# A change to a kernel

A Trainium2 kernel in raw Bass. Each change is traced through the code before it is run; then its result is given, and at the end why.

## The inputs

From the reference program:

~~~python
D_MODEL = 1024
BATCH = 1
SEQ = 1024
DEPTH = 2
EPS_RMS = 1e-6
EPS_LN = 1e-5
CONV_K = 4
CHUNK = 128
SSD_HEADS = 16
SSD_HEAD_DIM = 64
D_SSD = SSD_HEADS * SSD_HEAD_DIM
SSD_GROUPS = 2
SSD_STATE = 64
XBC = D_SSD + 2 * SSD_GROUPS * SSD_STATE
SGU_GROUPS = 8
SGU_CH = 128
D_SGU = SGU_GROUPS * SGU_CH
IN_COLS = D_SSD + XBC + SSD_HEADS + 2 * D_SGU
MIX_OUT = D_SSD + D_SGU
LRU_WIDTH = D_MODEL
LRU_HEADS = 8
LRU_BW = LRU_WIDTH // LRU_HEADS
LRU_C = 8.0
MOE_GROUPS = 4
EXPERTS_PER_GROUP = 8
N_EXPERTS = MOE_GROUPS * EXPERTS_PER_GROUP
TOP_K = 2
D_EXPERT = 512
DISPATCH_BLOCK = 128
N_EVEN = (DEPTH + 1) // 2
N_ODD = DEPTH // 2
kernel_name = "hybrid_ssd_sgu_rglru_hmoe"
~~~

The reference program's inputs, by name, type and shape:

~~~text
x: float32 [1, 1024, 1024]
norm_mix: float32 [2, 1024]
norm_ffn: float32 [2, 1024]
norm_final: float32 [1024]
ev_w_in: float32 [1, 1024, 4368]
ev_conv_w: float32 [1, 4, 1280]
ev_conv_b: float32 [1, 1280]
ev_dt_bias: float32 [1, 16]
ev_a_log: float32 [1, 16]
ev_d_skip: float32 [1, 16]
ev_ssd_norm: float32 [1, 1024]
ev_ln_v_g: float32 [1, 1024]
ev_ln_v_b: float32 [1, 1024]
ev_spatial_w: float32 [1, 8, 128, 128]
ev_spatial_b: float32 [1, 8, 128]
ev_w_out: float32 [1, 2048, 1024]
od_w_in: float32 [1, 1024, 2048]
od_conv_w: float32 [1, 4, 1024]
od_conv_b: float32 [1, 1024]
od_w_a: float32 [1, 8, 128, 128]
od_b_a: float32 [1, 1024]
od_w_i: float32 [1, 8, 128, 128]
od_b_i: float32 [1, 1024]
od_lam: float32 [1, 1024]
od_w_out: float32 [1, 1024, 1024]
moe_w_group: float32 [2, 1024, 4]
moe_b_group: float32 [2, 4]
moe_w_expert: float32 [2, 1024, 32]
moe_b_expert: float32 [2, 32]
moe_w1: float32 [2, 32, 1024, 512]
moe_w3: float32 [2, 32, 1024, 512]
moe_w2: float32 [2, 32, 512, 1024]
~~~

## The kernel

This version passes the check below. Parts that the changes do not touch are left out, as marked.

~~~python
from contextlib import ExitStack
import numpy as np
import concourse.bass as bass
from concourse import mybir
F32 = mybir.dt.float32
F32R = mybir.dt.float32r
BF16 = mybir.dt.bfloat16
I32 = mybir.dt.int32
U32 = mybir.dt.uint32
ALU = mybir.AluOpType
ACT = mybir.ActivationFunctionType
AX = mybir.AxisListType.X
P = 128
T = 1024
D = 1024
MT = T // P
KD = D // P
H = 16
HP = 64
SG = 2
# ... lines 21 to 23 left out
XBC0, DT0, U0, V0 = 1024, 2304, 2320, 3344
XTILES = 10
NE, EG, GE = 32, 4, 8
F = 512
LRU_C = 8.0
BLK = 128
OVF = (2 * T) // BLK - 1
YROWS = (NE + OVF) * BLK
EPS_RMS, EPS_LN = 1e-6, 1e-5
BIG = 1e30
# ... lines 34 to 47 stand in the diff
NORM_MIX0, LN_G, LN_B, SSD_NORM, NORM_FFN0, NORM_MIX1, NORM_FFN1, NORM_FINAL = range(8)
class Chain:
    def __init__(self, eng, sem):
        self.eng, self.sem, self.n = eng, sem, 0
# ... lines 52 to 56 left out
    def step(self, ins):
        self.add(ins)
        self.wait()
def trunk(nc, A, out):
    with ExitStack() as ctx:
        base = (nc.sbuf_base + 63) // 64 * 64
        place = [base]
# ... lines 64 to 68 left out
        def at(name, shape, dtype, offset):
            return nc.alloc_sbuf_tensor_at(name, shape, dtype, offset=offset)
        def sem(name):
            return ctx.enter_context(nc.semaphore(name))
        r_at = region(65536)
        r_raw = region(16384)
        r_whi = region(32768)
        r_wlo = region(32768)
        r_v = region(32768)
        ATH = at("act_t_hi", [P, KD, T], F32R, r_at)
        ATL = at("act_t_lo", [P, KD, T], F32R, r_at + 32768)
        WRAW = at("w_raw", [P, 2, 4, 512], F32, r_raw)
        WHI = at("w_hi", [P, 4, 4, 512], F32R, r_whi)
        WLO = at("w_lo", [P, 4, 4, 512], F32R, r_wlo)
        V = at("wide", [P, MT, D], F32, r_v)
# ... lines 84 to 91 left out
        SIL = at("moe_silu", [P, F], F32, r_v + 28672)
# ... lines 93 to 106 stand in the diff
        CONST = small("const", [P, 5 * P + 64])
        IDENT, UINC, USTR, IOTA, ONES = (CONST[:, P * i:P * (i + 1)] for i in range(5))
# ... lines 109 to 112 left out
        IDENTB, NEGB = CBF[:, 0:P], CBF[:, P:2 * P]
# ... lines 114 to 120 stand in the diff
        RSTD = small("rstd", [P, 56])
# ... lines 122 to 138 left out
        UT = [scratch("uz", f"t{i}", [P, 512]) for i in range(2)]
# ... lines 140 to 143 left out
        BCT = [scratch("ssd", n, [P, T]) for n in ("bt", "ct")]
        DT = scratch("ssd", "dt", [P, MT, H])
        ADT = scratch("ssd", "adt", [P, MT, H])
        CACC = [scratch("ssd", f"conv{i}", [P, T]) for i in range(2)]
        o_c = plans["ssd"] - 8192 + r_s
# ... lines 149 to 157 stand in the diff
        LOG = scratch("moe", "logits", [P, MT, EG + NE])
# ... lines 159 to 183 left out
        XRC = [scratch("lru", "xr", [P, T]), GAM[1]]
# ... lines 185 to 189 left out
        OXG = at("ovf_xg", [P, D], F32, r_v + 8192)
# ... lines 191 to 193 left out
        OGT = at("ovf_gt", [P, 4, P], F32, r_v + 20480)
# ... lines 195 to 201 stand in the diff
        HD = nc.dram_tensor("scratch_h", [T, D], F32).ap()
        YB = nc.dram_tensor("scratch_yb", [YROWS, D], F32).ap()
# ... lines 204 to 210 stand in the diff
        step_mm, step_use = sem("step_products"), sem("step_consumed")
        n_sq, n_ms, n_rstd, n_h = sem("norm_sq"), sem("norm_ms"), sem("norm_rstd"), sem("norm_h")
# ... lines 213 to 220 stand in the diff
        zero_st = sem("zeros_stored")
        r_mm, r_log = sem("router_products"), sem("router_logits")
        m_hi, m_lo, m_unit = sem("moe_hi"), sem("moe_lo"), sem("moe_unit_used")
        m_xtr, m_xhi, m_xlo = sem("moe_x_turned"), sem("moe_x_hi"), sem("moe_x_lo")
        m_silu, m_gmul, m_gtr = sem("moe_silu"), sem("moe_gated"), sem("moe_g_turned")
        m_ghi, m_glo, m_yev = sem("moe_g_hi"), sem("moe_g_lo"), sem("moe_y_out_of_psum")
# ... lines 227 to 240 left out
        dve_chain = Chain(nc.vector, dve_ch)
        def finished(eng, k):
            eng.drain().then_inc(phase_s, 1)
            eng.wait_ge(phase_s, 4 * k)
        def rows(t, m):
            return t[m * P:(m + 1) * P, :]
# ... lines 247 to 253 stand in the diff
            nc.scalar.activation(h, x, ACT.Square, accum_out=SS[:, q:q + 1]).then_inc(n_sq, 1)
        def dve_mean(dve, q):
            dve.wait_ge(n_sq, sq_index(q))
            nc.vector.tensor_scalar(MS[:, q:q + 1], SS[:, q:q + 1], 1.0 / D, EPS_RMS, ALU.mult, ALU.add).then_inc(n_ms, 1)
# ... lines 258 to 260 left out
        def dve_scale(dve, q, x, h, gain):
            dve.wait_ge(n_rstd, q + 1)
            nc.vector.scalar_tensor_tensor(out=h, in0=x, scalar=RSTD[:, q:q + 1], in1=gain, op0=ALU.mult,
                                           op1=ALU.mult).then_inc(n_h, 1)
# ... lines 265 to 277 left out
        def act_turn_hi(act, ti, m):
            for hb in range(2):
                act.wait_ge(n_tr, 2 * ti + hb + 1)
                nc.scalar.activation(ATH[:, 4 * hb:4 * hb + 4, m * P:(m + 1) * P],
                                     PS[:, 6 + hb, :].rearrange("p (c t) -> p c t", c=4), ACT.Copy).then_inc(n_hi, 1)
        def dve_turn_lo(dve, ti, m):
            for hb in range(2):
                dve.wait_ge(n_hi, 2 * ti + hb + 1)
# ... lines 286 to 299 stand in the diff
            w = SLICES[s][3]
            for h in range(2):
                act.wait_ge(raw_in[h], mixer_raw(s))
                if s >= 2:
                    act.wait_ge(pass_done, s - 1)
                nc.scalar.activation(WHI[:, 2 * (s % 2) + h, :, 0:w], WRAW[:, h, :, 0:w], ACT.Copy).then_inc(w_hi_done, 1)
        def dve_split(dve, s):
            w = SLICES[s][3]
            for h in range(2):
                dve.wait_ge(w_hi_done, 2 * s + h + 1)
                slot = 2 * (s % 2) + h
                nc.vector.tensor_tensor(WLO[:, slot, :, 0:w], WRAW[:, h, :, 0:w], WHI[:, slot, :, 0:w].bitcast(F32),
                                        ALU.subtract).then_inc(w_lo_done, 1)
        def three(o, lh, ll, rh, rl, first, last):
            nc.tensor.matmul(o, lh, rh, start=first, stop=False)
            nc.tensor.matmul(o, lh, rl, start=False, stop=False)
            return nc.tensor.matmul(o, ll, rh, start=False, stop=last)
        def pe_token_step(pe, s, m, u, u0):
            if m == 0:
                pe.wait_ge(w_lo_done, 2 * s + 2)
            if u - u0 >= 4:
                pe.wait_ge(step_use, u - 3)
            bank = (u - u0) % 4
            for k in range(KD):
                slot, c = 2 * (s % 2) + k // 4, k % 4
                mm = three(PS[:, bank, :], ATH[:, k, m * P:(m + 1) * P], ATL[:, k, m * P:(m + 1) * P],
                           WHI[:, slot, c, :], WLO[:, slot, c, :], k == 0, k == KD - 1)
            mm.then_inc(step_mm, 1)
        def pe_pass_end(s):
            nc.tensor.drain().then_inc(pass_done, 1)
        def pe_chan_step(pe, s, j, u, u0):
# ... lines 331 to 335 left out
            for nh in range(2):
                for k in range(KD):
                    slot, c = 2 * (s % 2) + k // 4, k % 4
# ... lines 339 to 344 left out
        def head_bc(t, m, n):
            return t[:, m, :].unsqueeze(2).to_broadcast([P, H, n])
# ... lines 347 to 380 left out
        def dve_phase0(dve):
# ... lines 382 to 390 left out
            dve.wait_ge(p_tok, 1)
            nc.vector.tensor_copy(COLV[:], PS[:, 5, 0:CV_N])
            dve.wait_ge(const_in, 16)
            nc.vector.tensor_copy(IDENTB, IDENT)
            nc.vector.tensor_scalar(NEGB, UINC, -1.0, BIG, ALU.add, ALU.mult)
        def pool_phase0(pool):
# ... lines 397 to 408 stand in the diff
                pe.wait_ge(n_h, m + 1)
                pe_turn(pe, m, HTILE[m % 2])
            pe.wait_ge(vec_in, 16 * VEC_DMAS)
            nc.tensor.transpose(PS[:, 5, 0:CV_N], V[0:CV_N, 0, 0:P], IDENT[0:CV_N, 0:CV_N]).then_inc(p_tok, 1)
# ... lines 413 to 478 left out
        def pe_spatial(pe, m):
            pe.wait_ge(n_h, Q_LN + m + 1)
            for hb in range(2):
                pe.wait_ge(d_tok, 2 + 2 * (m - 1) + hb + 1 if m else 2)
                for g in range(4):
                    mm = nc.tensor.matmul(PS[:, 4 + hb, g * P:(g + 1) * P], WSPT[:, 4 * hb + g, :],
                                          V[:, m, (4 * hb + g) * P:(4 * hb + g + 1) * P], start=True, stop=True)
                mm.then_inc(p_tok, 1)
# ... lines 487 to 493 stand in the diff
            for n in range(2):
                act_split(act, S_U + n + 1)
                for m in range(MT):
                    u = U_U + 8 * n + m
                    act.wait_ge(step_mm, u + 1)
# ... lines 499 to 510 left out
        def pool_phase2(pool):
            for n in range(2):
                for m in range(MT):
                    pool.wait_ge(d_tok, D_U + 8 * n + m + 1)
                    pool.dma_start(rows(YG, m)[:, n * 512:(n + 1) * 512], V[:, m, n * 512:(n + 1) * 512])\
                        .then_inc(tile_st[0], 16)
            pool.wait_ge(tile_st[0], 16 * 16)
        def pe_phase2(pe):
            for n in range(2):
# ... lines 520 to 564 stand in the diff
                    continue
# ... lines 566 to 568 left out
                acc = BCT[j] if j < 2 else CACC[j % 2]
                act.wait_ge(step_mm, U_X + j + 1)
                if j >= 5:
                    act.wait_ge(p_tok, P_X + 1 + 2 * (j - 4))
                nc.scalar.activation(acc[:], two_banks(2 * (j % 2)), ACT.Identity, bias=COLV[:, CV_CB + t:CV_CB + t + 1],
# ... lines 574 to 579 stand in the diff
            return A_X + (2 * j + 2 if j < 2 else 6 if j == 3 else 2 * j + 2)
        def act_softplus(act):
            act.wait_ge(d_tok, D_X + 1)
            nc.scalar.activation(SP2, SP1, ACT.Exp, scale=-1.0).then_inc(a_tok, 1)
            nc.scalar.activation(HROW[:, 1, :], HROW[:, 1, :], ACT.Exp).then_inc(a_tok, 1)
        def log1p_of(ch, u, z, w):
# ... lines 586 to 592 left out
                ch.step(nc.vector.tensor_scalar(u, u, 2.0 / c, None, ALU.add))
# ... lines 594 to 605 stand in the diff
                    dve.wait_ge(p_tok, P_X + 1)
                    ch.step(nc.vector.tensor_tensor(DT[:], PS[:, 4, 0:MT * H].rearrange("p (m h) -> p m h", m=MT),
                                                    HROW[:, 0, :].unsqueeze(1).to_broadcast([P, MT, H]), ALU.add))
                    dt = DT[:].rearrange("p m h -> p (m h)")
                    nc.vector.scalar_tensor_tensor(out=SP1, in0=dt, scalar=-1.0, in1=dt, op0=ALU.mult, op1=ALU.max).then_inc(d_tok, 1)
# ... lines 611 to 621 left out
                src = two_banks(2 * (j % 2))
                for tap in (2, 1, 0):
                    sh = 3 - tap
                    w = COLV[:, CV_CW + 10 * tap + t:CV_CW + 10 * tap + t + 1]
                    ins = nc.vector.scalar_tensor_tensor(out=acc[:, sh:], in0=src[:, :T - sh], scalar=w, in1=acc[:, sh:],
# ... lines 627 to 629 left out
                    else:
# ... lines 631 to 642 stand in the diff
            pe.wait_ge(step_use, U_X + 1)
            for nh in range(2):
                for k in range(KD):
                    slot, c = k // 4, k % 4
# ... lines 647 to 650 left out
            for j in range(3, 12):
# ... lines 652 to 661 left out
                if j >= 4:
                    i = j - 1
                    pe.wait_ge(a_tok, a_count(i))
                    for hb in range(2):
                        if i == 3:
                            pe.wait_ge(d_tok, D_X + 1)
                        else:
                            pe.wait_ge(d_tok, D_X + 1 + 2 * (i - 4) + hb + 1)
                        for q in range(4):
                            m = 4 * hb + q
# ... lines 672 to 711 stand in the diff
                                              start=True, stop=True)
# ... lines 713 to 735 stand in the diff
            act.wait_ge(d_tok, D_S + 1)
            for t in (ECL, ECS):
# ... lines 738 to 751 stand in the diff
            dve.wait_ge(gain_in[1], 32)
            dve.wait_ge(p_tok, P_S + 1)
            ch.add(nc.vector.memset(STATE[:], 0.0))
            ch.add(nc.vector.tensor_copy(CSC[:].rearrange("p m h -> p (m h)"), PS[:, 0, 0:P]))
            ch.add(nc.vector.tensor_copy(ECL[:].rearrange("p m h -> p (m h)"), PS[:, 1, 0:P]))
            ch.wait()
            ch.step(nc.vector.tensor_copy(ECS[:], CSC[:]))
            nc.vector.tensor_tensor(DEC[:], ECL[:], CSC[:], ALU.subtract).then_inc(d_tok, 1)
# ... lines 760 to 766 stand in the diff
                xs = V[:, m, :].rearrange("p (h n) -> p h n", h=H)
# ... lines 768 to 805 stand in the diff
                pool_rstd(pool, Q_SSD + m)
        def sp_router_w(sp, layer):
            if layer:
                sp.wait_ge(r_mm, 8)
            sp.dma_start(WR[:, :, 0:EG], A["moe_w_group"][layer].rearrange("(c p) g -> p c g", p=P)).then_inc(wr_in, 16)
            sp.dma_start(WR[:, :, EG:], A["moe_w_expert"][layer].rearrange("(c p) g -> p c g", p=P)).then_inc(wr_in, 16)
        def sp_residual(sp, layer, n):
            src = A["x"][0] if layer == 0 else X2
            for m in range(MT):
                j = 8 * n + m
                if j >= 2:
                    sp.wait_ge(step_use, (U_O if layer else U_A) + j - 1)
                sp.dma_start(RES[m % 2][:], rows(src, m)[:, n * 512:(n + 1) * 512]).then_inc(res_in[m % 2], 16)
        def res_count(layer, j):
# ... lines 820 to 846 stand in the diff
                pe.wait_ge(n_lo, 2 * (T_SGU + m) + 2)
                pe_token_step(pe, 11, m, U_A + 16 + m, U_A)
            pe_pass_end(11)
            pe_last_pass(pe, 0, 12, U_A + 24, U_A)
# ... lines 851 to 914 left out
        def act_phase6(act):
            act_split(act, 10)
            act_split(act, 11)
            for m in range(MT):
                act.wait_ge(step_mm, U_A + 8 + m + 1)
                act_turn_hi(act, T_SGU + m, m)
            act_split(act, 12)
            act_last_pass(act, 0, U_A + 24)
        def dve_phase6(dve):
# ... lines 924 to 940 left out
        def pool_phase6(pool):
            pool_last_pass(pool, 0, U_A + 24)
# ... lines 943 to 950 left out
        def pe_route(pe, layer):
            pe.wait_ge(d_tok, D_R[layer] + 2)
            for i in range(MT - 1):
                nc.tensor.matmul(PS[:, 0, (i + 1) * NE:MT * NE].rearrange("p (m e) -> p m e", e=NE), ONES,
                                 MM[:, i, :].unsqueeze(1).to_broadcast([P, MT - 1 - i, NE]), start=(i == 0), stop=False,
                                 skip_group_check=True)
            nc.tensor.matmul(PS[:, 0, 0:MT * NE], USTR, MM[:].rearrange("p m e -> p (m e)"), start=False, stop=True,
                             skip_group_check=True)
# ... lines 959 to 1236 left out
            def step(i, par):
                e = 2 * i + par if isinstance(i, int) else NE
                lo(i, par, 0)
                lo(i, par, 1)
                if e >= 1:
                    gate(i, par)
                x_lo(i, par)
                lo(i, par, 2)
                lo(i, par, 3)
                if e >= 1:
                    g_lo(i, par)
                    lo(i, par, 4)
                    lo(i, par, 5)
# ... lines 1250 to 1307 left out
        def pool_ovf(pool, layer):
            def body(s):
                pool.wait_ge(o_v[layer], s * 6 + (OV_B + 2))
                pool.sem_inc(gather_go, 1)
                pool.indirect_dma_start(out=OXG[:], out_offset=None, in_=HD[:, :],
                                        in_offset=bass.IndirectOffsetOnAxis(ap=OIDX[:, 0:1], axis=0)).then_inc(o_xg[layer], 16)
                pool.wait_ge(o_yst[layer], s * 16 + 16)
            ovf_loop(pool, body)
# ... lines 1316 to 1344 left out
        def act_ovf(act, layer):
            def body(s):
                act.wait_ge(o_p[layer], s * 5 + (OP_B + 3))
                nc.scalar.activation(OSIL[:], PS[:, 0, :], ACT.Silu).then_inc(o_a[layer], 1)
            ovf_loop(act, body)
        def dve_ovf(dve, layer):
# ... lines 1351 to 1451 left out
        def lru_n(t, i):
# ... lines 1453 to 1459 stand in the diff
                sp_slice(sp, s)
# ... lines 1461 to 1522 left out
        def dve_phase11(dve):
# ... lines 1524 to 1533 left out
            for j in range(2 * KD + 1):
                if j in (4, 8, 12):
                    dve_split(dve, S_I + 1 + j // 4)
                if KD <= j < 2 * KD:
                    t = j - KD
                    dve.wait_ge(l_a, ident_n(t))
                    src, acc = two_banks(2 * (j % 2)), XRC[t % 2]
# ... lines 1541 to 1549 left out
                if j > KD:
# ... lines 1551 to 1553 left out
                    dve.wait_ge(step_use, U_I + KD + t + 1)
# ... lines 1555 to 1557 left out
                    ch.step(nc.vector.tensor_tensor(ig, ig, th, ALU.mult))
# ... lines 1559 to 1565 stand in the diff
        def pe_phase12(pe):
            pe.wait_ge(l_lo, KD)
            for m in range(MT):
                pe_token_step(pe, S_O, m, U_O + m, U_O)
            pe_pass_end(S_O)
            pe_last_pass(pe, 1, S_O + 1, U_O + 8, U_O)
        def act_phase12(act):
            for k in range(KD):
                nc.scalar.activation(ATH[:, k, :], V[:, k, :], ACT.Copy).then_inc(l_hi, 1)
            act_split(act, S_O + 1)
            act_last_pass(act, 1, U_O + 8)
        def dve_phase12(dve):
            for k in range(KD):
                dve.wait_ge(l_hi, k + 1)
                nc.vector.tensor_tensor(ATL[:, k, :], V[:, k, :], ATH[:, k, :].bitcast(F32), ALU.subtract).then_inc(l_lo, 1)
            for m in range(MT):
                if m == 1:
                    dve_split(dve, S_O + 1)
                dve_add_res(dve, 1, m, 0, U_O + m, U_O)
            dve_last_pass(dve, 1, U_O + 8, lambda m: dve_add_res(dve, 1, m, 1, U_O + 8 + m, U_O))
        def pool_phase12(pool):
            pool_last_pass(pool, 1, U_O + 8)
        @block.sync
        def _(sp):
# ... lines 1590 to 1596 stand in the diff
            for layer in range(2):
                if layer:
# ... lines 1599 to 1610 stand in the diff
            act_phase0(act)
            finished(act, 1)
            act_phase1(act)
# ... lines 1614 to 1642 stand in the diff
            finished(dve, 1)
            dve_phase1(dve)
# ... lines 1645 to 1673 stand in the diff
            finished(pool, 1)
            pool_phase1(pool)
# ... lines 1676 to 1701 stand in the diff
            finished(pe, 1)
            pe_phase1(pe)
# ... lines 1704 to 1732 stand in the diff
    c[:, 0:P] = np.eye(P)
# ... lines 1734 to 1756 left out
~~~

## The check

Each version is built for the chip and then run in the instruction-level simulator with its race detector on. The run must end, and the outputs must be finite and agree with the reference within bounds. A version can fail by a data race, a semaphore race, a deadlock, NaN or inf, wrong values, a read of memory that it has not written, or a refusal by the build. The simulator fills memory that was never written with NaN and refuses most reads of bytes that still belong to an earlier tile.

## Change 1, to the kernel above

~~~diff
--- before.py
+++ after.py
@@ -34,14 +34,14 @@
 SLICES = (
     [("ev_w_in", 0, V0, 512), ("ev_w_in", 0, V0 + 512, 512),
      ("ev_w_in", 0, U0, 512), ("ev_w_in", 0, U0 + 512, 512),
+     ("ev_w_in", 0, XBC0 + 1024, 272), ("ev_w_in", 0, XBC0, 512), ("ev_w_in", 0, XBC0 + 512, 512),
      ("ev_w_in", 0, 0, 512), ("ev_w_in", 0, 512, 512),
-     ("ev_w_in", 0, XBC0 + 1024, 272), ("ev_w_in", 0, XBC0, 512), ("ev_w_in", 0, XBC0 + 512, 512),
      ("ev_w_out", 0, 0, 512), ("ev_w_out", 0, 512, 512),
      ("ev_w_out", 1024, 0, 512), ("ev_w_out", 1024, 512, 512)]
     + [("od_w_in", 0, c, 512) for c in (0, 512, 1024, 1536)]
     + [("od_w_out", 0, 0, 512), ("od_w_out", 0, 512, 512)]
 )
-S_V, S_U, S_Z, S_X2, S_X0, S_A, S_B, S_I, S_O = 0, 2, 4, 6, 7, 9, 11, 13, 17
+S_V, S_U, S_X2, S_X0, S_Z, S_A, S_I, S_O = 0, 2, 4, 5, 7, 9, 13, 17
 N_SL0 = 13
 CV_CW, CV_CB, CV_SB = 0, 40, 50
 CV_OW, CV_OB, CV_BA, CV_BI, CV_LAM, CV_N = 58, 90, 98, 106, 114, 122
@@ -93,14 +93,8 @@
         GAT = at("moe_gated", [P, F], F32, r_v + 30720)
         CX = [at(f"comb_x{i}", [P, D], F32, r_v + 4096 * i) for i in range(4)]
         CY = [at(f"comb_y{i}", [P, D], F32, r_v + 16384 + 4096 * i) for i in range(4)]
-        XD = at("ssd_xd", [P, H, HP], F32, r_whi)
-        XDD = at("ssd_xdd", [P, H, HP], F32, r_whi + 4096)
-        EX = [at(f"ssd_e{i}", [P, 4, P], F32, r_whi + 8192 + 2048 * i) for i in range(2)]
-        STATE = at("ssd_state", [P, 8, HP], F32, r_whi + 12288)
-        BM = at("ssd_b", [P, P], F32, r_whi + 14336)
-        ZS = [at(f"ssd_z{i}", [P, D], F32, r_wlo + 4096 * i) for i in range(2)]
-        YT = at("ssd_t", [P, H, HP], F32, r_wlo + 8192)
-        YS = at("ssd_y", [P, H, HP], F32, r_wlo + 12288)
+        EX = [at(f"ssd_e{i}", [P, 4, P], F32, r_raw + 8192 + 2048 * i) for i in range(2)]
+        ZS = at("ssd_z", [P, D], F32, r_raw + 12288)
         def small(name, shape, dtype=F32):
             n = int(np.prod(shape[1:])) * (2 if dtype == BF16 else 4)
             return at(name, shape, dtype, region(n))
@@ -114,7 +108,10 @@
         COLV = small("colvecs", [P, CV_N])
         HROW = small("head_rows", [P, 3, H])
         RB = small("router_bias", [P, 2, EG + NE])
+        BM = at("ssd_b", [P, P], F32, place[0])
         WR = small("router_w", [P, KD, EG + NE])
+        XDD = at("ssd_xdd", [P, H, HP], F32, place[0])
+        ECL = at("ssd_ecl", [P, MT, H], F32, place[0])
         GAM = [small(f"gain{i}", [P, D]) for i in range(2)]
         SS = small("ss", [P, 56])
         MS = small("ms", [P, 56])
@@ -149,9 +146,9 @@
         CSC = at("ssd_cs", [P, MT, H], F32, o_c)
         DEC = at("ssd_dec", [P, MT, H], F32, o_c + 512)
         ECS = at("ssd_ecs", [P, MT, H], F32, o_c + 1024)
-        ECL = at("ssd_ecl", [P, MT, H], F32, o_c + 1536)
-        ECL2 = at("ssd_ecl2", [P, MT, 8], F32, o_c + 2048)
-        NCL = at("ssd_ncl", [P, MT, H], F32, o_c + 2560)
+        ECL2 = at("ssd_ecl2", [P, MT, 8], F32, o_c + 1536)
+        XD = at("ssd_xd", [P, H, HP], F32, o_c + 1792)
+        STATE = at("ssd_state", [P, 8, HP], F32, o_c + 5888)
         RES = [scratch("moe", f"res{i}", [P, 512]) for i in range(2)]
         HM = [scratch("moe", f"h{i}", [P, D]) for i in range(2)]
         HTF = scratch("moe", "ht", [P, KD, P])
@@ -195,7 +192,6 @@
         OY = at("ovf_y", [P, D], F32, r_v + 22528)
         OIDX = at("ovf_idx", [P, 1], I32, r_v + 26624)
         PS = ctx.enter_context(nc.psum_tensor("psum", [P, 8, 512], F32))
-        ZD = nc.dram_tensor("scratch_z", [T, D], F32).ap()
         YG = nc.dram_tensor("scratch_ysgu", [T, D], F32).ap()
         XM = nc.dram_tensor("scratch_xmid", [T, D], F32).ap()
         X2 = nc.dram_tensor("scratch_x2", [T, D], F32).ap()
@@ -204,7 +200,7 @@
         phase_s = sem("phase_finished")
         const_in, vec_in, wsp_in, wr_in = sem("const_in"), sem("vectors_in"), sem("spatial_w_in"), sem("router_w_in")
         gain_in = [sem("gain_in0"), sem("gain_in1")]
-        dve_ch, act_ch, pool_ch = sem("dve_chain"), sem("act_chain"), sem("pool_chain")
+        dve_ch, cb_done = sem("dve_chain"), sem("cb_done")
         dve_loop = [sem("ovf_pos_set0"), sem("ovf_pos_set1")]
         raw_in = [sem(f"raw_in{i}") for i in range(12)]
         w_hi_done, w_lo_done, pass_done = sem("w_hi_done"), sem("w_lo_done"), sem("pass_done")
@@ -213,8 +209,7 @@
         n_tr, n_hi, n_lo = sem("tile_turned"), sem("turned_hi"), sem("turned_lo")
         x_in = [sem("x_in0"), sem("x_in1")]
         tile_st = [sem("tile_stored0"), sem("tile_stored1")]
-        z_st = [sem("z_stored0"), sem("z_stored1")]
-        z_in = [sem("z_in0"), sem("z_in1")]
+        yg_in = [sem("ysgu_in0"), sem("ysgu_in1")]
         res_in = [sem("residual_in0"), sem("residual_in1")]
         a_tok, d_tok, p_tok, g_tok = sem("act_step"), sem("dve_step"), sem("pe_step"), sem("pool_step")
         h_st, xm_st = [sem("h_stored0"), sem("h_stored1")], sem("xmid_stored")
@@ -247,7 +242,7 @@
         Q_MIX0, Q_LN, Q_SSD, Q_FFN, Q_MIX1, Q_FIN = 0, 8, 16, (24, 40), 32, 48
         T_MIX0, T_SSD, T_SGU, T_FFN, T_MIX1 = 0, 8, 16, (24, 40), 32
         L_OF = {0: 0, 8: 8, 16: 16, 32: 24}
-        U_V, U_U, U_Z, U_X, U_A, U_I, U_O = 0, 16, 32, 48, 59, 91, 107
+        U_V, U_U, U_X, U_A, U_I, U_O = 0, 16, 32, 43, 75, 91
         def sq_index(q):
             return q + 1 if q < 8 else q - 7
         def act_square(q, x, h):
@@ -286,14 +281,16 @@
                 sl = (slice(None), slice(4 * hb, 4 * hb + 4), slice(m * P, (m + 1) * P))
                 nc.vector.tensor_tensor(ATL[sl], PS[:, 6 + hb, :].rearrange("p (c t) -> p c t", c=4),
                                         ATH[sl].bitcast(F32), ALU.subtract).then_inc(n_lo, 1)
-        def sp_slice(sp, s):
+        def sp_half_slice(sp, s, h):
             name, r0, c0, w = SLICES[s]
             src = A[name][0, r0:r0 + D, c0:c0 + w].rearrange("(h c p) n -> h p c n", p=P, c=4)
+            sp.dma_start(WRAW[:, h, :, 0:w], src[h]).then_inc(raw_in[h], 16)
+        def sp_slice(sp, s):
             for h in range(2):
                 n = 2 * s + h
                 if n >= 2:
                     sp.wait_ge(w_lo_done, n - 1)
-                sp.dma_start(WRAW[:, h, :, 0:w], src[h]).then_inc(raw_in[h], 16)
+                sp_half_slice(sp, s, h)
         def mixer_raw(s):
             return 16 * (s + 1 + (16 if s >= N_SL0 else 0))
         def act_split(act, s):
@@ -397,12 +394,6 @@
             pool.wait_ge(const_in, 16)
             for m in range(MT):
                 pool_rstd(pool, m)
-            nc.gpsimd.memset(V[:, 1, :], 0.0).then_inc(g_tok, 1)
-            pool.wait_ge(g_tok, 1)
-            for b in range(OVF):
-                r0 = (NE + b) * BLK
-                pool.dma_start(YB[r0:r0 + BLK, :], V[:, 1, :]).then_inc(zero_st, 16)
-            pool.wait_ge(zero_st, 16 * OVF)
         def pe_phase0(pe):
             pe.wait_ge(const_in, 16)
             for m in range(MT):
@@ -487,7 +478,6 @@
         def sp_phase2(sp):
             sp.wait_ge(n_h, Q_LN + MT)
             sp.dma_start(GAM[1][:], A["ev_ssd_norm"].to_broadcast([P, D])).then_inc(gain_in[1], 16)
-            sp.dma_start(GAM[0][:], A["norm_ffn"][0:1, :].to_broadcast([P, D])).then_inc(gain_in[0], 16)
             for s in (3, 4):
                 sp_slice(sp, s)
         def act_phase2(act):
@@ -520,45 +510,16 @@
                 for m in range(MT):
                     pe_token_step(pe, S_U + n, m, U_U + 8 * n + m, U_U)
                 pe_pass_end(S_U + n)
-        def sp_phase3(sp):
-            for s in (5, 6):
-                sp_slice(sp, s)
-        def act_phase3(act):
-            for n in range(2):
-                act_split(act, S_Z + n + 1)
-                for m in range(MT):
-                    j = 8 * n + m
-                    act.wait_ge(step_mm, U_Z + j + 1)
-                    if j >= 2:
-                        act.wait_ge(z_st[m % 2], 16 * (j // 2))
-                    nc.scalar.activation(UT[m % 2][:], PS[:, j % 4, :], ACT.Silu).then_inc(step_use, 1)
-        def dve_phase3(dve):
-            for n in range(2):
-                dve_split(dve, S_Z + n + 1)
-        def pool_phase3(pool):
-            for j in range(16):
-                n, m = divmod(j, 8)
-                pool.wait_ge(step_use, U_Z + j + 1)
-                pool.dma_start(rows(ZD, m)[:, n * 512:(n + 1) * 512], UT[m % 2][:]).then_inc(z_st[m % 2], 16)
-            for i in range(2):
-                pool.wait_ge(z_st[i], 16 * 8)
-        def pe_phase3(pe):
-            for n in range(2):
-                for m in range(MT):
-                    pe_token_step(pe, S_Z + n, m, U_Z + 8 * n + m, U_Z)
-                pe_pass_end(S_Z + n)
         def sp_phase4(sp):
-            for s in (7, 8, 9):
+            for s in (5, 6, 7, 8):
                 sp_slice(sp, s)
         CH_OF = {0: 8, 1: 9, **{3 + i: i for i in range(8)}}
         A_X = 0
         def act_phase4(act):
-            act_split(act, 7)
+            act_split(act, 5)
             for j in range(11):
-                if j == 3:
-                    act_split(act, 8)
-                if j == 7:
-                    act_split(act, 9)
+                if j in (3, 7):
+                    act_split(act, 6 if j == 3 else 7)
                 if j == 2:
                     act.wait_ge(step_mm, U_X + 3)
                     nc.scalar.activation(CACC[0][0:H, :], two_banks(0)[0:H], ACT.Copy).then_inc(step_use, 1)
@@ -574,6 +535,7 @@
                                      scale=COLV[:, CV_CW + 30 + t:CV_CW + 31 + t]).then_inc(a_tok, 1)
                 act.wait_ge(step_use, U_X + j + 1)
                 nc.scalar.activation(acc[:], acc[:], ACT.Silu).then_inc(a_tok, 1)
+            act_split(act, 8)
         P_X = 19
         D_X = D_U + 16
         def a_count(j):
@@ -594,12 +556,10 @@
             ch.step(nc.vector.tensor_tensor(u, u, z, ALU.mult))
         def dve_phase4(dve):
             ch = dve_chain
-            dve_split(dve, 7)
+            dve_split(dve, 5)
             for j in range(11):
-                if j == 3:
-                    dve_split(dve, 8)
-                if j == 7:
-                    dve_split(dve, 9)
+                if j in (3, 7):
+                    dve_split(dve, 6 if j == 3 else 7)
                 if j == 2:
                     continue
                 if j == 4:
@@ -631,12 +591,20 @@
                         ins.then_inc(step_use, 1)
                 if j >= 4:
                     dve_xs(dve, j - 1)
+            dve_split(dve, 8)
             dve_xs(dve, 10)
         def dve_xs(dve, j):
             for hb in range(2):
                 dve.wait_ge(p_tok, P_X + 1 + 2 * (j - 3) + hb + 1)
                 nc.vector.tensor_copy(V[:, 4 * hb:4 * hb + 4, (j - 3) * P:(j - 2) * P],
                                       PS[:, 4 + hb, :].rearrange("p (m c) -> p m c", m=4)).then_inc(d_tok, 1)
+        def pool_phase4(pool):
+            nc.gpsimd.memset(GAM[0][:], 0.0).then_inc(g_tok, 1)
+            pool.wait_ge(g_tok, 1)
+            for b in range(OVF):
+                r0 = (NE + b) * BLK
+                pool.dma_start(YB[r0:r0 + BLK, :], GAM[0][:]).then_inc(zero_st, 16)
+            pool.wait_ge(zero_st, 16 * OVF)
         def pe_phase4(pe):
             for j in range(2):
                 pe_chan_step(pe, S_X2, j, U_X + j, U_X)
@@ -672,40 +640,49 @@
                             mm = nc.tensor.transpose(PS[:, 4 + hb, q * P:(q + 1) * P], CACC[i % 2][:, m * P:(m + 1) * P], IDENT)
                         mm.then_inc(p_tok, 1)
         P_S, D_S, A_S = P_X + 17, D_X + 17, A_X + 6 + 16
-        PPC, DPC, APC = 11, 13, 4
+        PPC, DPC, APC = 13, 13, 7
         P_S1, D_S1, A_S1 = P_S + 1, D_S + 2, A_S + 1
+        PC_CB, PC_DEC, PC_Z, PC_YO, PC_YD, PC_ST = 1, (2, 3, 7, 10), (4, 8), 5, (6, 9, 11, 12), 13
+        DC_XDD, DC_BM, DC_DIFF, DC_SC, DC_ST, DC_Y = 2, 3, (4, 6, 8, 10), (5, 7, 9, 11), 12, 13
+        AC_EXP, AC_Z, AC_SILU = (1, 2, 4, 6), (3, 5), 7
         def sp_phase5(sp):
+            sp.wait_ge(w_lo_done, 2 * S_A - 1)
+            sp_half_slice(sp, S_A, 0)
             sp.wait_ge(phase_s, 4 * 5)
-            for m in range(MT):
-                if m >= 2:
-                    sp.wait_ge(d_tok, D_S1 + DPC * (m - 2) + 12)
-                sp.dma_start(ZS[m % 2][:], rows(ZD, m)).then_inc(z_in[m % 2], 16)
-        def zs_count(m):
-            return 16 * (m // 2 + 1)
+            sp_half_slice(sp, S_A, 1)
         def pe_phase5(pe):
             adt = ADT[:].rearrange("p m h -> p (m h)")
             nc.tensor.matmul(PS[:, 0, 0:P], UINC, adt, start=True, stop=True)
             nc.tensor.matmul(PS[:, 1, 0:P], ONES, adt, start=True, stop=True).then_inc(p_tok, 1)
-            for m in range(MT):
-                d0 = D_S1 + DPC * m
+            pe.wait_ge(w_lo_done, 2 * S_A)
+            for m in range(MT):
+                d0, a0 = D_S1 + DPC * m, A_S1 + APC * m
                 t = slice(m * P, (m + 1) * P)
-                pe.wait_ge(d_tok, d0)
-                nc.tensor.matmul(PS[:, 4, 0:P], BCT[0][0:64, t], BCT[1][0:64, t], start=True, stop=True)
-                nc.tensor.transpose(PS[:, 4, 256:256 + P], BCT[0][:, t], IDENT)
-                nc.tensor.matmul(PS[:, 5, 0:P], BCT[0][64:128, t], BCT[1][64:128, t], start=True, stop=True).then_inc(p_tok, 1)
+                pe.wait_ge(d_tok, d0 - DPC + DC_SC[3] if m else d0)
+                for g in range(SG):
+                    nc.tensor.matmul(PS[:, 4, g * P:(g + 1) * P], BCT[0][64 * g:64 * g + 64, t], BCT[1][64 * g:64 * g + 64, t],
+                                     start=True, stop=True).then_inc(cb_done, 1)
+                    pe.wait_ge(cb_done, 2 * m + g + 1)
+                nc.tensor.transpose(PS[:, 4, 2 * P:3 * P], BCT[0][:, t], IDENT).then_inc(p_tok, 1)
                 if m >= 2:
                     pe.wait_ge(n_lo, 2 * (T_SSD + m - 2) + 2)
                     pe.wait_ge(n_hi, 2 * (T_SSD + m - 2) + 2)
                 def decay_rows(q):
                     for i in range(4):
                         nc.tensor.matmul(PS[:, 6 + q % 2, i * P:(i + 1) * P],
-                                              ADT[:, m, 4 * q + i:4 * q + i + 1].to_broadcast([P, P]), UINC,
-                                              start=(i == 0), stop=False, skip_group_check=True)
+                                         ADT[:, m, 4 * q + i:4 * q + i + 1].to_broadcast([P, P]), UINC,
+                                         start=(i == 0), stop=False, skip_group_check=True)
                     mm = nc.tensor.matmul(PS[:, 6 + q % 2, :], IDENTB, NEGB.unsqueeze(1).to_broadcast([P, 4, P]),
                                           start=False, stop=True, skip_group_check=True)
                     mm.then_inc(p_tok, 1)
+                def z_half(n):
+                    for k in range(KD):
+                        slot, c = 2 * ((S_Z + n) % 2) + k // 4, k % 4
+                        mm = three(PS[:, 5, :], ATH[:, k, t], ATL[:, k, t], WHI[:, slot, c, :], WLO[:, slot, c, :],
+                                   k == 0, k == KD - 1)
+                    mm.then_inc(p_tok, 1)
                 def y_diag(q):
-                    pe.wait_ge(d_tok, d0 + 5 + 2 * q)
+                    pe.wait_ge(d_tok, d0 + DC_SC[q])
                     for i in range(4):
                         h = 4 * q + i
                         mm = nc.tensor.matmul(PS[:, h // 8, (h % 8) * HP:(h % 8 + 1) * HP], EX[q % 2][:, i, :], XD[:, h, :],
@@ -713,23 +690,32 @@
                     mm.then_inc(p_tok, 1)
                 decay_rows(0)
                 decay_rows(1)
+                if m:
+                    pe.wait_ge(d_tok, d0 - DPC + DC_ST)
+                z_half(0)
+                pe.wait_ge(d_tok, d0)
                 for g in range(SG):
                     mm = nc.tensor.matmul(PS[:, 2 + g, :], BCT[1][64 * g:64 * g + 64, t],
                                           STATE[64 * g:64 * g + 64].rearrange("p h n -> p (h n)"), start=True, stop=True)
                 mm.then_inc(p_tok, 1)
                 y_diag(0)
                 decay_rows(2)
+                pe.wait_ge(a_tok, a0 + AC_Z[0])
+                z_half(1)
                 y_diag(1)
                 decay_rows(3)
                 y_diag(2)
                 y_diag(3)
+                pe.wait_ge(a_tok, a0 + AC_Z[1])
                 for g in range(SG):
-                    mm = nc.tensor.matmul(PS[64 * g:64 * g + 64, 4, :], BM[:, 64 * g:64 * g + 64],
+                    mm = nc.tensor.matmul(PS[64 * g:64 * g + 64, 5, :], BM[:, 64 * g:64 * g + 64],
                                           XDD[:, 8 * g:8 * g + 8, :].rearrange("p h n -> p (h n)"), start=True, stop=True)
                 mm.then_inc(p_tok, 1)
                 if m:
                     pe.wait_ge(n_h, Q_SSD + m)
                     pe_turn(pe, T_SSD + m - 1, V[:, m - 1, :])
+            pe_pass_end(S_Z)
+            pe_pass_end(S_Z + 1)
             pe.wait_ge(n_h, Q_SSD + MT)
             pe_turn(pe, T_SSD + MT - 1, V[:, MT - 1, :])
         def act_phase5(act):
@@ -738,14 +724,28 @@
                 nc.scalar.activation(t[:], t[:], ACT.Exp)
             nc.scalar.activation(DEC[:], DEC[:], ACT.Exp).then_inc(a_tok, 1)
             for m in range(MT):
-                d0 = D_S1 + DPC * m
-                for q in range(4):
-                    act.wait_ge(d_tok, d0 + 4 + 2 * q)
+                d0, p0, a0 = D_S1 + DPC * m, P_S1 + PPC * m, A_S1 + APC * m
+                def exp(q):
+                    act.wait_ge(d_tok, d0 + DC_DIFF[q])
                     nc.scalar.activation(EX[q % 2][:], EX[q % 2][:], ACT.Exp).then_inc(a_tok, 1)
+                def z_copy(n):
+                    act.wait_ge(p_tok, p0 + PC_Z[n])
+                    nc.scalar.activation(ZS[:, n * 512:(n + 1) * 512], PS[:, 5, :], ACT.Copy).then_inc(a_tok, 1)
+                exp(0)
+                exp(1)
+                if m:
+                    act.wait_ge(n_sq, sq_index(Q_SSD + m - 1))
+                z_copy(0)
+                exp(2)
+                z_copy(1)
+                exp(3)
+                act.wait_ge(a_tok, a0 + AC_Z[1])
+                nc.scalar.activation(ZS[:], ZS[:], ACT.Silu).then_inc(a_tok, 1)
                 if m:
                     act_turn_hi(act, T_SSD + m - 1, m - 1)
-                act.wait_ge(d_tok, d0 + 12)
-                act_square(Q_SSD + m, YS[:].rearrange("p h n -> p (h n)"), V[:, m, :])
+                act.wait_ge(d_tok, d0 + DC_Y)
+                act_square(Q_SSD + m, V[:, m, :], ZS[:])
+            act_split(act, S_A)
             act_turn_hi(act, T_SSD + MT - 1, MT - 1)
         def dve_phase5(dve):
             ch = dve_chain
@@ -760,7 +760,6 @@
             dve.wait_ge(a_tok, A_S1)
             ch.step(nc.vector.tensor_copy(ECL2[0:64], ECL[0:64, :, 0:8]))
             nc.vector.tensor_copy(ECL2[64:128], ECL[64:128, :, 8:16]).then_inc(d_tok, 1)
-            flat = lambda t: t[:].rearrange("p h n -> p (h n)")
             for m in range(MT):
                 d0, p0, a0 = D_S1 + DPC * m, P_S1 + PPC * m, A_S1 + APC * m
                 dve.wait_ge(d_tok, d0)
@@ -768,38 +767,38 @@
                 nc.vector.tensor_tensor(XD[:], xs, head_bc(DT, m, HP), ALU.mult).then_inc(d_tok, 1)
                 dve.wait_ge(d_tok, d0 + 1)
                 nc.vector.tensor_tensor(XDD[:], XD[:], head_bc(DEC, m, HP), ALU.mult).then_inc(d_tok, 1)
-                dve.wait_ge(p_tok, p0 + 1)
-                nc.vector.tensor_copy(BM[:], PS[:, 4, 256:256 + P]).then_inc(d_tok, 1)
-                if m:
-                    dve_scale(dve, Q_SSD + m - 1, flat(YS), V[:, m - 1, :], GAM[1][:])
-                r_at = (2, 3, 6, 8)
+                dve.wait_ge(p_tok, p0 + PC_CB)
+                nc.vector.tensor_copy(BM[:], PS[:, 4, 2 * P:3 * P]).then_inc(d_tok, 1)
                 for q in range(4):
                     e = EX[q % 2]
-                    dve.wait_ge(p_tok, p0 + r_at[q])
+                    dve.wait_ge(p_tok, p0 + PC_DEC[q])
                     nc.vector.tensor_tensor(e[:], PS[:, 6 + q % 2, :].rearrange("p (i t) -> p i t", i=4),
                                             CSC[:, m, 4 * q:4 * q + 4].unsqueeze(2).to_broadcast([P, 4, P]),
                                             ALU.subtract).then_inc(d_tok, 1)
-                    dve.wait_ge(a_tok, a0 + q + 1)
-                    nc.vector.tensor_tensor(e[:], e[:], PS[:, 4 + q // 2, 0:P].unsqueeze(1).to_broadcast([P, 4, P]),
+                    if q == 0 and m:
+                        dve_scale(dve, Q_SSD + m - 1, V[:, m - 1, :], V[:, m - 1, :], GAM[1][:])
+                    dve.wait_ge(a_tok, a0 + AC_EXP[q])
+                    g = q // 2
+                    nc.vector.tensor_tensor(e[:], e[:], PS[:, 4, g * P:(g + 1) * P].unsqueeze(1).to_broadcast([P, 4, P]),
                                             ALU.mult).then_inc(d_tok, 1)
+                ch.step(nc.vector.tensor_tensor(STATE[:], STATE[:], ECL2[:, m, :].unsqueeze(2).to_broadcast([P, 8, HP]),
+                                                ALU.mult))
+                dve.wait_ge(p_tok, p0 + PC_ST)
+                nc.vector.tensor_tensor(STATE[:], STATE[:], PS[:, 5, :].rearrange("p (h n) -> p h n", n=HP),
+                                        ALU.add).then_inc(d_tok, 1)
+                yo = PS[:, 2:4, :].rearrange("p b (h n) -> p (b h) n", n=HP)
+                yd = PS[:, 0:2, :].rearrange("p b (h n) -> p (b h) n", n=HP)
+                ch.step(nc.vector.tensor_tensor(XD[:], xs, HROW[:, 2, :].unsqueeze(2).to_broadcast([P, H, HP]), ALU.mult))
+                ch.step(nc.vector.tensor_tensor(xs, yo, head_bc(ECS, m, HP), ALU.mult))
+                ch.step(nc.vector.tensor_tensor(xs, yd, xs, ALU.add))
+                ch.step(nc.vector.tensor_tensor(xs, xs, XD[:], ALU.add))
+                dve.wait_ge(a_tok, a0 + AC_SILU)
+                nc.vector.tensor_tensor(V[:, m, :], V[:, m, :], ZS[:], ALU.mult).then_inc(d_tok, 1)
                 if m:
                     dve_turn_lo(dve, T_SSD + m - 1, m - 1)
-                dve.wait_ge(p_tok, p0 + 10)
-                yo = PS[:, 2:4, :].rearrange("p b (h n) -> p (b h) n", n=HP)
-                yd = PS[:, 0:2, :].rearrange("p b (h n) -> p (b h) n", n=HP)
-                ch.step(nc.vector.tensor_tensor(YT[:], yo, head_bc(ECS, m, HP), ALU.mult))
-                ch.step(nc.vector.tensor_tensor(YS[:], yd, YT[:], ALU.add))
-                ch.step(nc.vector.tensor_tensor(YT[:], xs, HROW[:, 2, :].unsqueeze(2).to_broadcast([P, H, HP]), ALU.mult))
-                ch.step(nc.vector.tensor_tensor(YS[:], YS[:], YT[:], ALU.add))
-                dve.wait_ge(z_in[m % 2], zs_count(m))
-                nc.vector.tensor_tensor(flat(YS), flat(YS), ZS[m % 2][:], ALU.mult).then_inc(d_tok, 1)
-                ch.step(nc.vector.tensor_tensor(STATE[:], STATE[:], ECL2[:, m, :].unsqueeze(2).to_broadcast([P, 8, HP]),
-                                                ALU.mult))
-                dve.wait_ge(p_tok, p0 + 11)
-                nc.vector.tensor_tensor(STATE[:], STATE[:], PS[:, 4, :].rearrange("p (h n) -> p h n", n=HP),
-                                        ALU.add).then_inc(d_tok, 1)
                 dve_mean(dve, Q_SSD + m)
-            dve_scale(dve, Q_SSD + MT - 1, flat(YS), V[:, MT - 1, :], GAM[1][:])
+            dve_scale(dve, Q_SSD + MT - 1, V[:, MT - 1, :], V[:, MT - 1, :], GAM[1][:])
+            dve_split(dve, S_A)
             dve_turn_lo(dve, T_SSD + MT - 1, MT - 1)
         def pool_phase5(pool):
             for m in range(MT):
@@ -820,27 +819,27 @@
             return 16 * (8 * layer + j // 2 + 1)
         def sp_phase6(sp):
             sp_slice(sp, 10)
+            sp.dma_start(GAM[0][:], A["norm_ffn"][0:1, :].to_broadcast([P, D])).then_inc(gain_in[0], 16)
             sp_router_w(sp, 0)
-            sp.wait_ge(phase_s, 4 * 6)
             sp_residual(sp, 0, 0)
             sp_slice(sp, 11)
             for m in range(MT):
                 if m >= 2:
                     sp.wait_ge(n_tr, 2 * (T_SGU + m - 1))
-                sp.dma_start(HM[m % 2][:], rows(YG, m)).then_inc(z_in[m % 2], 16)
+                sp.dma_start(HM[m % 2][:], rows(YG, m)).then_inc(yg_in[m % 2], 16)
                 j = 8 + m
                 sp.wait_ge(step_use, U_A + j - 1)
                 sp.dma_start(RES[m % 2][:], rows(A["x"][0], m)[:, 512:1024]).then_inc(res_in[m % 2], 16)
             sp_slice(sp, 12)
         def yg_count(m):
-            return 16 * (4 + m // 2 + 1)
+            return 16 * (m // 2 + 1)
         def pe_phase6(pe):
             for m in range(MT):
                 pe_token_step(pe, 9, m, U_A + m, U_A)
             pe_pass_end(9)
             for m in range(MT):
                 pe_token_step(pe, 10, m, U_A + 8 + m, U_A)
-                pe.wait_ge(z_in[m % 2], yg_count(m))
+                pe.wait_ge(yg_in[m % 2], yg_count(m))
                 pe_turn(pe, T_SGU + m, HM[m % 2])
             pe_pass_end(10)
             for m in range(MT):
@@ -1453,7 +1452,7 @@
             return min(t + 2, KD) + 5 * t + i
         def sp_phase11(sp):
             sp_slice(sp, 14)
-            sp.wait_ge(phase_s, 4 * 11)
+            sp.wait_ge(phase_s, 4 * 10)
             for t in range(4):
                 sp_gate_w(sp, t)
             for s in (15, 16, 17):
@@ -1559,7 +1558,7 @@
                     ch.step(nc.vector.tensor_tensor_scan(th, a, ig, 0.0, ALU.mult, ALU.add))
                     nc.vector.tensor_tensor(V[:, t, :], th, V[:, t, :], ALU.mult).then_inc(l_v, 1)
         def sp_phase12(sp):
-            sp.wait_ge(phase_s, 4 * 12)
+            sp.wait_ge(phase_s, 4 * 11)
             sp.dma_start(GAM[0][:], A["norm_ffn"][1:2, :].to_broadcast([P, D])).then_inc(gain_in[0], 16)
             for n in range(2):
                 sp_residual(sp, 1, n)
@@ -1590,7 +1589,6 @@
             sp_phase0(sp)
             sp_phase1(sp)
             sp_phase2(sp)
-            sp_phase3(sp)
             sp_phase4(sp)
             sp_phase5(sp)
             sp_phase6(sp)
@@ -1599,12 +1597,12 @@
                     sp_phase11(sp)
                     sp_phase12(sp)
                 sp_moe_prefetch(sp, layer)
-                sp.wait_ge(phase_s, 4 * (8 + 6 * layer))
+                sp.wait_ge(phase_s, 4 * (7 + 6 * layer))
                 sp_moe(sp, layer)
                 sp_ovf(sp, layer)
                 if layer == 0:
                     sp_slice(sp, S_I)
-                sp.wait_ge(phase_s, 4 * (10 + 6 * layer))
+                sp.wait_ge(phase_s, 4 * (9 + 6 * layer))
                 sp_combine(sp, layer)
         @block.scalar
         def _(act):
@@ -1614,29 +1612,27 @@
             finished(act, 2)
             act_phase2(act)
             finished(act, 3)
-            act_phase3(act)
+            act_phase4(act)
             finished(act, 4)
-            act_phase4(act)
+            act_phase5(act)
             finished(act, 5)
-            act_phase5(act)
+            act_phase6(act)
             finished(act, 6)
-            act_phase6(act)
-            finished(act, 7)
             for layer in range(2):
                 if layer:
                     act_phase11(act)
+                    finished(act, 11)
+                    act_phase12(act)
                     finished(act, 12)
-                    act_phase12(act)
-                    finished(act, 13)
                 act_route(act, layer)
+                finished(act, 7 + 6 * layer)
+                act_moe(act, layer)
                 finished(act, 8 + 6 * layer)
-                act_moe(act, layer)
+                act_ovf(act, layer)
                 finished(act, 9 + 6 * layer)
-                act_ovf(act, layer)
-                finished(act, 10 + 6 * layer)
                 act_combine(act, layer)
                 if layer == 0:
-                    finished(act, 11)
+                    finished(act, 10)
         @block.vector
         def _(dve):
             dve_phase0(dve)
@@ -1645,29 +1641,27 @@
             finished(dve, 2)
             dve_phase2(dve)
             finished(dve, 3)
-            dve_phase3(dve)
+            dve_phase4(dve)
             finished(dve, 4)
-            dve_phase4(dve)
+            dve_phase5(dve)
             finished(dve, 5)
-            dve_phase5(dve)
+            dve_phase6(dve)
             finished(dve, 6)
-            dve_phase6(dve)
-            finished(dve, 7)
             for layer in range(2):
                 if layer:
                     dve_phase11(dve)
+                    finished(dve, 11)
+                    dve_phase12(dve)
                     finished(dve, 12)
-                    dve_phase12(dve)
-                    finished(dve, 13)
                 dve_route(dve, layer)
+                finished(dve, 7 + 6 * layer)
+                dve_moe(dve, layer)
                 finished(dve, 8 + 6 * layer)
-                dve_moe(dve, layer)
+                dve_ovf(dve, layer)
                 finished(dve, 9 + 6 * layer)
-                dve_ovf(dve, layer)
-                finished(dve, 10 + 6 * layer)
                 dve_combine(dve, layer)
                 if layer == 0:
-                    finished(dve, 11)
+                    finished(dve, 10)
         @block.gpsimd
         def _(pool):
             pool_phase0(pool)
@@ -1676,26 +1670,25 @@
             finished(pool, 2)
             pool_phase2(pool)
             finished(pool, 3)
-            pool_phase3(pool)
+            pool_phase4(pool)
             finished(pool, 4)
+            pool_phase5(pool)
             finished(pool, 5)
-            pool_phase5(pool)
+            pool_phase6(pool)
             finished(pool, 6)
-            pool_phase6(pool)
-            finished(pool, 7)
             for layer in range(2):
                 if layer:
+                    finished(pool, 11)
+                    pool_phase12(pool)
                     finished(pool, 12)
-                    pool_phase12(pool)
-                    finished(pool, 13)
+                finished(pool, 7 + 6 * layer)
+                pool_moe(pool, layer)
                 finished(pool, 8 + 6 * layer)
-                pool_moe(pool, layer)
+                pool_ovf(pool, layer)
                 finished(pool, 9 + 6 * layer)
-                pool_ovf(pool, layer)
-                finished(pool, 10 + 6 * layer)
                 pool_combine(pool, layer)
                 if layer == 0:
-                    finished(pool, 11)
+                    finished(pool, 10)
         @block.tensor
         def _(pe):
             pe_phase0(pe)
@@ -1704,29 +1697,27 @@
             finished(pe, 2)
             pe_phase2(pe)
             finished(pe, 3)
-            pe_phase3(pe)
+            pe_phase4(pe)
             finished(pe, 4)
-            pe_phase4(pe)
+            pe_phase5(pe)
             finished(pe, 5)
-            pe_phase5(pe)
+            pe_phase6(pe)
             finished(pe, 6)
-            pe_phase6(pe)
-            finished(pe, 7)
             for layer in range(2):
                 if layer:
                     pe_phase11(pe)
+                    finished(pe, 11)
+                    pe_phase12(pe)
                     finished(pe, 12)
-                    pe_phase12(pe)
-                    finished(pe, 13)
                 pe_route(pe, layer)
+                finished(pe, 7 + 6 * layer)
+                pe_moe(pe, layer)
                 finished(pe, 8 + 6 * layer)
-                pe_moe(pe, layer)
+                pe_ovf(pe, layer)
                 finished(pe, 9 + 6 * layer)
-                pe_ovf(pe, layer)
-                finished(pe, 10 + 6 * layer)
                 pe_combine(pe, layer)
                 if layer == 0:
-                    finished(pe, 11)
+                    finished(pe, 10)
 def constants():
     c = np.zeros((P, 5 * P + 64), np.float32)
     r = np.arange(P)
~~~

### Trace

1. The hunks in order.
 - SLICES moves the z columns behind the XBC slices; S_X2, S_X0, S_Z, S_A = 4, 5, 7, 9.
 - XD, XDD, EX, STATE, BM, ZS leave r_whi/r_wlo; EX and ZS go to r_raw + 8192 and + 12288. YT and YS go.
 - BM, XDD, ECL are placed at `place[0]` before WR and GAM.
 - ECL2, XD, STATE go to o_c + 1536, + 1792, + 5888.
 - ZD, z_st, z_in, act_ch, pool_ch go; cb_done, yg_in come. U_X, U_A, U_I, U_O shift by 16.
 - sp_half_slice is split out. The zero store of YB moves to pool_phase4 with GAM[0]; the GAM[0] load moves to sp_phase6. Phase 3 is removed.
 - Phase 4 splits 5, 6, 7, 8; phase 5 computes z on PE in bank 5; phase numbers drop by one.

2. Space. WRAW is [P,2,4,512] F32, 16384 bytes; half 0 is 0..8191, half 1 is 8192..16383. EX takes 8192..12287, ZS 12288..16383, all inside half 1. XDD is 4096 bytes at GAM[0]? The declarations are BM at place[0] (512 bytes) before WR; WR is 8*36*4 = 1152 bytes, so BM fits. Then `XDD = at(..., place[0])` and `ECL = at(..., place[0])` follow with nothing advancing `place` between. `at` only calls alloc_sbuf_tensor_at; `region` is what advances. So XDD and ECL both start at GAM[0]'s offset: XDD 0..4095, ECL 0..511. Question: does ECL's life end before XDD's first write?

3. ECL: written by DVE copy from bank 1, read by the subtract into DEC, exponentiated by ACT, then read twice into ECL2. The second read is `nc.vector.tensor_copy(ECL2[64:128], ...).then_inc(d_tok, 1)`, which raises d_tok to D_S + 2 = D_S1. The loop starts with `dve.wait_ge(d_tok, d0)`, d0 = D_S1, before XD, XDD. The first copy is a ch.step. ECL is dead when XDD is written; chunk reads use ECL2 only. Closed.

4. o_c region: CSC 0..511, DEC 512..1023, ECS 1024..1535, ECL2 is MT*8*4 = 256 bytes at 1536..1791, XD 1792..5887, STATE 8*64*4 = 2048 at 5888..7935. `o_c = plans["ssd"] - 8192 + r_s` gives 8192 bytes. It fits if the plan ended past CACC[1] or deliberately overlaps CACC (2 x 4096), which is dead after phase 4: the p_tok waits of dve_xs(10) precede finished 4. The WRAW half 1 and ECL are likewise phase 5 memory.

5. GAM[0] in phase 4: memset, wait g_tok 1, stores of 4096-byte rows. Old readers: DVE gains of phase 0 and 1 are behind finished 3. The g_tok count: the memset was the first g_tok increment before and any later pool increments keep their place, if none falls in phases 1 to 2; the printed pool_phase2 has none. pool_phase1 is left out. zero_st waits finish before finished 4, so XDD/ECL writes in phase 5 are ordered. The LN_G/LN_B gain loads into GAM precede phase 2.
 gain_in[0] counts keep their order: the ffn load is one later in time, not in number. In sp_phase6 it comes after sp_slice(10), which waits w_lo_done 19 and 20. Question: is XDD dead then?

6. Weights. Slice s half h waits w_lo_done n-1, n = 2s+h. sp_phase4 loads 5..8. Slice 8: waits 15, 16, that is slice 7's splits. In phase 4, ACT splits 5 at the start, 6 at j=3, 7 at j=7, 8 at the end; act_split(s) waits pass_done s-1, meaning s-1 passes (0..s-2). Split 8 waits pass_done 7: passes 0..6. Slices 4, 5, 6 are phase 4's, so the PE has ended 7 passes by the end of phase 4. Split 7 at j=7 waits pass_done 6: pass 5 is XBC0, steps 3..6, ended before step 7. That matches old act_split(9) waiting pass 7 of the old S_X0. Slice 4 was split in phase 2, by `act_split(act, S_U + n + 1)`, giving 3 and 4; loaded by (3, 4). pe_phase4's k//4 without 2*(s%2): S_X2 = 4 is even, slot base 0. Old was 6, even. Good.

7. Deadlock at the end of phase 4: ACT split 8 needs pass 6 finished, which needs PE step 10. PE's transposes of i = j-1 in step j need a_count(i). After j=10 PE must turn i=10, needing a_count(10) from ACT's Silu of j=10, issued before act_split(8). DVE does dve_xs(9), dve_split(8), dve_xs(10). If the PE's pass end comes before or after the last turn, both work unless the turn waits d_tok for dve_xs(10) itself; it waits D_X+1+2*(i-4)+hb+1 = D_X+13+hb+1, that is dve_xs(9)'s counts. Fine. ACT bank writes do not occur in split.

8. Slices 7 and 8 in slots: S_Z + n = 7 gives slots 2,3; 8 gives 0,1. Slice 9 wants slots 2,3, in use by z until the end. act_split(S_A) waits pass_done 8, passes 0..7; pe_pass_end(S_Z) is issued after the loop. It waits raw_in for 9 too.
 sp_phase5: wait w_lo_done 17 (slice 8 half 0 done), load half 0 of 9 into WRAW 0..8191. Then waits phase_s 20, the finish of phase 5, then half 1 over EX/ZS. But ACT's act_split(9) is inside act_phase5, before finished(act, 5)!

9. Check that. act_split(9) waits raw_in[h] ≥ mixer_raw(9) for h = 1. Half 1 of slice 9 is issued after phase_s 4*5 = 20. phase_s counts: which barrier is 5? `act_phase4; finished(act, 4); act_phase5; finished(act, 5)`. finished(k) adds one per engine and waits 4k; four engines (scalar, vector, gpsimd, tensor). Count 20 needs all four to finish phase 5. ACT reaches finished(5) only after act_phase5 returns, which contains act_split(act, S_A).

10. The block order in the printed diff: act: phase0, finished 1, phase1, finished 2, phase2, finished 3, `act_phase4(act)`, finished 4, `act_phase5(act)`, finished 5, act_phase6. So within act_phase5 phase_s can reach at most 16 plus pool's and others' single arrivals, 19 at most while ACT has not drained. act_split's h = 1 trip: `act.wait_ge(raw_in[h], mixer_raw(s))`, mixer_raw(9) = 16*10 = 160. raw_in[1] receives 16 per slice 0..8 = 144 before that, the tenth only from `sp_half_slice(sp, S_A, 1)`, behind `sp.wait_ge(phase_s, 4 * 5)`.

11. Can another increment of raw_in[1] fill it? SP issues in its own program order; every later sp_slice stands behind that same wait. raw_in has 12 entries used by MoE on later SP instructions, also behind. Other engines' loads of raw_in before phase 5 do not appear. So ACT waits for 160, SP waits for 20, and ACT's drain increment for 20 lies behind its wait. DVE's dve_split(S_A) then waits w_hi_done 20 and never finishes phase 5 either. Cycle closed.

12. The remaining places. Does anything fail before the end of phase 5? Bank 5 z_half: bank 5 was read by state add; `d0 - DPC + DC_ST` orders it, and a_tok AC_Z orders half 1 and the state product. Bank 4's CB reads are ordered by DC_SC[3], with DVE's BM copy earlier. Different row tiles 0 and 64 writing bank 4 are separated by cb_done. y_diag(0) of chunk m+1 writes banks 0, 1 after d0+5, past the DVE yd reads. ATH overwrites of token block m-1 occur in act_turn_hi after exp(3) of m, later than z of m-1. ZS: z_copy(0) waits n_sq of m-1, whose square writes ZS, and DVE's multiply precedes that square. V[m] scale waits n_rstd, which follows the square. STATE scale is after PE's yo product, since y_diag(0) onwards is in order and PC_DEC[2] was waited on. In old code PDC 12 used; counts: PE per chunk 1+2+1+1+1+1+1+1+1+1+1+1 = 13; ACT 4+2+1 = 7; DVE 1+1+1+8+1+1 = 13. They agree. Chunk loop runs through to its end.

13. Forecast: the chunk arithmetic and reused memory appear consistent, but the split of slice 9 in phase 5 waits on a load that is issued only once phase 5 has finished on all four engines. This is certain on every schedule, so a hang is expected after the last chunk.

Verdict before the run: it deadlocks (chance of passing: 4 in 100).

### Result

The version deadlocked.

~~~text
DeadlockException: Deadlock detected!
simulate(): machine quiescent with 8 timeline(s) still parked — deadlock:
  The program has branches, so an instruction said to be still to come may never run.
  Core 0: PE is stuck at I-7894 (EventSemaphore, just before kernel.py:311): phase_finished (Sem100) is 18 and must be >= 20. PL I-4907 (Drain, just before kernel.py:1265) would add 1, but comes 26 instructions after I-4864, where PL is stuck; 41 more instructions would add to it.
  Core 0: DVE is stuck at I-3284 (TensorTensor, kernel.py:308): w_hi_done (Sem123) is 19 and must be >= 20. ACT I-1443 (Activation, kernel.py:302) would add 1, but comes 1 instruction after I-1442, where ACT is stuck; 18 more instructions would add to it.
  Core 0: SP is stuck at I-252 (DMACopy, kernel.py:287): phase_finished (Sem100) is 18 and must be >= 20. PL I-4907 (Drain, just before kernel.py:1265) would add 1, but comes 26 instructions after I-4864, where PL is stuck; 41 more instructions would add to it.
  Core 0: PL is stuck at I-4864 (EventSemaphore, just before kernel.py:255): phase_finished (Sem100) is 18 and must be >= 20. ACT I-1448 (Drain, just before kernel.py:302) would add 1, but comes 4 instructions after I-1442, where ACT is stuck; 41 more instructions would add to it.
  Core 0: ACT is stuck at I-1442 (EventSemaphore, just before kernel.py:302): raw_in1 (Sem112) is 144 and must be >= 160. SP I-252 (DMACopy, kernel.py:287) would add 16, but SP is stuck at it; 15 more instructions would add t
~~~

## Trying a fix

Steps 8 to 11 found it: ACT's raw_in1 stands at 144 of 160, SP's phase_finished at 18 of 20. SP needs the last use of EX and ZS instead; the last chunk's `act_square` follows every such use and precedes `act_split(act, S_A)`.

~~~diff
--- before.py
+++ after.py
@@ -649,5 +649,5 @@
             sp.wait_ge(w_lo_done, 2 * S_A - 1)
             sp_half_slice(sp, S_A, 0)
-            sp.wait_ge(phase_s, 4 * 5)
+            sp.wait_ge(n_sq, sq_index(Q_SSD + MT - 1))
             sp_half_slice(sp, S_A, 1)
         def pe_phase5(pe):
~~~

The awaited count is 16, raised by ACT before its split, so the cycle opens. That square waits for DC_Y, behind PC_ST, so EX, ZS, XDD, BM and the chunk scratch are dead. The new risk is that SP enters phase 6 before barrier 5: its first loads into GAM[0], WR and RES likely touch only that dead memory. Left-out lines, or a fault in phase 6 never reached before, could still fail the run. Chance of passing: 80 in 100.

The patched version passed the check.

The run confirms that the hang is gone and that no check in the simulator fails; the patched version was not run on a chip. The patch cures the fault and keeps the split of slice 9 in phase 5. It adds no wait beyond the last use of `EX` and `ZS`. SP now enters phase 6 without waiting for barrier 5. The "likely" about GAM[0], WR and RES partly rests on left-out lines of the scratch plan.

## Why change 1 failed

The rule comes from the code and the message: a wait cannot be met by an increment that lies behind it. Before the change phase 5 held no split, and the same `4 * 5` in `sp_phase5` meant the end of phase 4, so SP could wait there safely. With phase 3 removed and the barriers renumbered, that count means the end of phase 5, and the load of slice 9's second half now stands behind it. A chip would hang as well (not run): the Trainium skill's page "Debugging Trainium Hangs" names unsatisfiable semaphore waits as a cause.

The trace in hindsight. The trace's forecast was right. Steps 8 to 11 decided it; their 160, 144 and 20 recount correctly, and "19 at most" holds as a bound, the run showing 18.

Step 1 is false in "BM, XDD, ECL are placed at `place[0]` before WR and GAM": only `BM` precedes `WR`; `XDD` and `ECL` come after it, as step 2 says. Step 12 is wrong in "In old code PDC 12 used": no constant has that name, and the old ones are `PPC` = 11 and `DPC` = 13. It is also wrong that `y_diag(0)` writes banks 0 and 1: with `h // 8` heads 0 to 3 go to bank 0 only, and bank 1 is first written by `y_diag(2)`. The order that the step draws from it still holds.

Steps 4 and 5 rest on left-out lines for the scratch plan and for `pool_phase1`. Step 5 leaves "is XDD dead then?" unanswered; it is, because the state products that read `XDD` come before `PC_ST` and so before the split that `sp_slice(10)` waits for. The patched version keeps these placements and passes, which settles those doubts for the simulator.

To carry over. When a load is moved behind a phase barrier, or the barriers are renumbered around it, check that no engine waits for that load before it arrives at the same barrier. If the load overwrites phase buffers, look for the last use of those buffers as the point to wait on.
